# A change to a kernel

A Trainium2 kernel in Tile for eight cores. Each change is traced through the code before it is run; then its result is given, and at the end why.

## The inputs

From the reference program:

~~~python
D_MODEL = 1024
BATCH = 1
SEQ = 256
DEPTH = 2
HEAD_DIM = 64
N_MIXERS = 2
MOBA_HEADS = 16
MOBA_BLOCK = 256
MOBA_TOPK = 3
MOBA_Q_CHUNK = 32
DIL_GROUPS = ((128, 1), (512, 4), (2048, 16))
DIL_HEADS_PER_GROUP = 4
DIL_HEADS = DIL_HEADS_PER_GROUP * len(DIL_GROUPS)
DIL_BLOCK = 128
D_FF = 4 * D_MODEL
ROPE_THETA = 10000.0
LN_EPS = 1e-5
DEEPNORM_ALPHA = (2.0 * DEPTH) ** 0.25
DEEPNORM_BETA = (8.0 * DEPTH) ** -0.25
N_LAYERS_A = (DEPTH + N_MIXERS - 1) // N_MIXERS
N_LAYERS_B = DEPTH // N_MIXERS
kernel_name = "hybrid_moba_dilated_sqrelu_deepnorm"
_drawn_inputs = setup_float32
def setup_float32(seed: int = 0) -> dict:
    key = jax.random.key(0)
    ks = jax.random.split(key, 12)
    f32 = jnp.float32
    moba_w = MOBA_HEADS * HEAD_DIM
    dil_w = DIL_HEADS * HEAD_DIM
    x = jax.random.normal(ks[0], (BATCH, SEQ, D_MODEL), f32)
    moba_w_qkv = jax.random.normal(ks[1], (N_LAYERS_A, D_MODEL, 3 * moba_w), f32) * D_MODEL ** -0.5
    moba_w_o = jax.random.normal(ks[2], (N_LAYERS_A, moba_w, D_MODEL), f32) * (moba_w ** -0.5 * DEEPNORM_BETA)
    dil_w_qkv = jax.random.normal(ks[3], (N_LAYERS_B, D_MODEL, 3 * dil_w), f32) * D_MODEL ** -0.5
    dil_w_o = jax.random.normal(ks[4], (N_LAYERS_B, dil_w, D_MODEL), f32) * (dil_w ** -0.5 * DEEPNORM_BETA)
    mlp_w_in = jax.random.normal(ks[5], (DEPTH, D_MODEL, D_FF), f32) * D_MODEL ** -0.5
    mlp_w_out = jax.random.normal(ks[6], (DEPTH, D_FF, D_MODEL), f32) * (D_FF ** -0.5 * DEEPNORM_BETA)
    ln_mix_g = 1.0 + 0.02 * jax.random.normal(ks[7], (DEPTH, D_MODEL), f32)
    ln_mix_b = 0.02 * jax.random.normal(ks[8], (DEPTH, D_MODEL), f32)
    ln_mlp_g = 1.0 + 0.02 * jax.random.normal(ks[9], (DEPTH, D_MODEL), f32)
    ln_mlp_b = 0.02 * jax.random.normal(ks[10], (DEPTH, D_MODEL), f32)
    return {"x": x, "moba_w_qkv": moba_w_qkv, "moba_w_o": moba_w_o,
            "dil_w_qkv": dil_w_qkv, "dil_w_o": dil_w_o,
            "mlp_w_in": mlp_w_in, "mlp_w_out": mlp_w_out,
            "ln_mix_g": ln_mix_g, "ln_mix_b": ln_mix_b,
            "ln_mlp_g": ln_mlp_g, "ln_mlp_b": ln_mlp_b}
def setup_float32(seed=0):
    import zlib
    import numpy as np
    out = dict(_drawn_inputs(seed))
    spreads = {}
    factors = {}
    for name, (base, spread) in spreads.items():
        noise = np.random.default_rng([zlib.crc32(name.encode()), seed]).standard_normal(out[name].shape)
        drawn = base * np.exp(spread * noise) if base else spread * noise
        out[name] = __import__('jax').numpy.asarray(drawn.astype(out[name].dtype))
    for name, factor in factors.items():
        out[name] = (out[name] * factor).astype(out[name].dtype)
    return out
def setup_inputs():
    return {k: jnp.asarray(v).astype(jnp.bfloat16) for k, v in setup_float32(0).items()}
~~~

## The kernel

This version passes the check below. Parts that the changes do not touch are left out, as marked.

~~~python
import numpy as np
import ml_dtypes
import concourse.bass as bass
from concourse import mybir
BF = mybir.dt.bfloat16
F32 = mybir.dt.float32
ACT = mybir.ActivationFunctionType
ALU = mybir.AluOpType
AX = mybir.AxisListType
ALPHA = float((2.0 * 2) ** 0.25)
EPS = 1e-5
NEG = -1.0e30
D = 1024
def input_shard_spec():
    m = ("core_a", "core_b", "hbm")
    return {
        "mlp_w_in": (None, None, m),
        "mlp_w_out": (None, m, None),
    }
def _tables():
    inv = 1.0 / (10000.0 ** (np.arange(0, 64, 2, dtype=np.float32) / 64))
    ang = np.arange(256, dtype=np.float32)[:, None] * inv[None, :]
    cos, sin = np.cos(ang).T, np.sin(ang).T
    c128 = np.tile(cos, (4, 1))
    s128 = np.concatenate([-sin, sin, -sin, sin], 0)
    ident = np.eye(128)
    perm = np.zeros((128, 128))
# ... lines 28 to 32 left out
    mb = np.zeros((2, 128, 3, 256), np.float32)
# ... lines 34 to 40 left out
    mb = mb[:, :, [0, 2, 1], :].astype(ml_dtypes.bfloat16)
# ... lines 42 to 45 left out
def kernel(tc, ins, outs):
# ... lines 47 to 49 left out
    PE, DV, SC, SP = nc.tensor, nc.vector, nc.scalar, nc.sync
# ... lines 51 to 55 left out
    ET = mybir.EngineType
# ... lines 57 to 60 left out
    ):
        uid = [0]
        def T(shape, dt=BF, name=None):
            uid[0] += 1
            return sb.tile(shape, dt, name=f"{name or 't'}{uid[0]}")
        def PS(bank, shape, dt=F32, name="p"):
            uid[0] += 1
            return pp.tile(shape, dt, name=f"{name}{uid[0]}", offset=2048 * bank)
        def gate(later, earlier):
            tc.add_manual_dep(
                later.ins, earlier.ins.name,
                mybir.DependencyInfo(mybir.DependencyClass.Sync, mybir.DependencyReason.DATA),
                reason="pace the load behind an exchange",
            )
        zero = T([128, 512], BF, "zero")
        DV.memset(zero[:], 0.0)
        scratch = PS(7, [128, 512])
        def warm(n, cols=512):
            for _ in range(n):
                PE.matmul(scratch[:, 0:cols], lhsT=zero[:, 0:128], rhs=zero[:, 0:cols], start=True, stop=True)
# ... lines 81 to 83 left out
        SC.dma_start(out=tabs[:, 0:128], in_=tabs_d[:, 0:128])
        SC.dma_start(out=xs[:, 1, :], in_=x[0, 128:256, :])
        pid = SP.partition_id()
        SC.preload_act_table_set("natural_log_exp_and_others")
        ident, tri = tabs[:, 0:128], tabs[:, 256:384]
        perm_t = T([128, 128], BF, "perm")
        perm = perm_t[:]
# ... lines 91 to 120 left out
        def load_win(l, after, fs=(0, 1)):
            v = ins["mlp_w_in"][l].rearrange("(k p) f -> p k f", p=128)
            for f in fs:
                for i in range(2):
                    sl = slice(f + 4 * i, f + 4 * i + 3, 2)
                    d = SP.dma_start(out=win[l][:, sl, :], in_=v[:, sl, :])
                    gate(d, after)
        def load_wout(l, after, lo=0, hi=4):
            v = ins["mlp_w_out"][l].rearrange("(k p) f -> p k f", p=128)
            for i in range(lo, hi):
                d = SP.dma_start(out=wout[l][:, i, :], in_=v[:, i, :])
                gate(d, after)
# ... lines 133 to 136 left out
        WORD = [(1, 0), (1, 1), (0, 0), (0, 1), (1, 2), (0, 2), (2, 0), (2, 1), (2, 2)]
        def load_wB(lo, hi, after):
            for pos in range(lo, hi):
                t, g = WORD[pos]
                d = SP.dma_start(out=wB[:, :, pos, :], in_=dqkv[:, :, bass.ds(hi64 + 768 * t + 256 * g, 64)])
                gate(d, after)
        mb = T([128, 768], BF, "mb")
# ... lines 144 to 146 left out
        def load_B(after):
            SP.dma_start(
                out=mb[:],
                in_=mb_d[:, :, :, :].rearrange("h q g k -> h q (g k)")[bass.ds(half, 1)].rearrange("h q k -> (h q) k"),
            )
            SP.dma_start(out=woB1[0:64, :, :], in_=dwo[0])
            SP.dma_start(out=woB1[64:128, :, :], in_=dwo[1])
            for b_ in range(2):
                SP.dma_start(out=woB2[64 * b_:64 * b_ + 64, :, :], in_=dwo[2][:, b_::2, :])
# ... lines 156 to 165 left out
        NS = 27
        G = [list(range(8))]
        with tc.collective(replica_groups=G, shared_outs=[t[:] for t in shared], sems=NS) as cc:
            sem_i = [0]
            def xch(dst, src, pat):
                dst, src = (t[:] if not isinstance(t, bass.AP) else t for t in (dst, src))
                s = cc.sems[sem_i[0]]
                sem_i[0] += 1
                kw = dict(rearrange=pat) if pat.split("->")[0].count("S") else dict(repeat=pat)
                inc = cc.remote_dma_broadcast_einops(dst, src, remote_sem=s, **kw)
                cc.wait_inc(s, inc, acquire=[dst])
# ... lines 177 to 200 left out
            def proj(p, w):
                for k in range(8):
                    PE.matmul(p[:], lhsT=w[:, k, :], rhs=xT[:, k, :], start=(k == 0), stop=(k == 7))
# ... lines 204 to 217 left out
            SA = [[PS(2 + 2 * t + h, [128, 128 + 128 * t]) for h in range(2)] for t in range(2)]
            PE.matmul(pQp[:], lhsT=perm, rhs=rawq[:], start=True, stop=True)
            for t in range(2):
                for h in range(2):
                    PE.matmul(SA[t][h][:], lhsT=ident, rhs=tri3[:, 128 * t:128 + 256 * t], start=True, stop=False)
            def rot(dst, raw, pp_, cos, sin, t=None):
                rows, n = raw.shape[0], raw.shape[1]
                t1, t2 = T([rows, n], BF, "t1"), T([rows, n], BF, "t2")
                DV.tensor_mul(t1[:], raw, cos)
                DV.tensor_mul(t2[:], pp_, sin)
                if dst is not None:
                    DV.tensor_add(dst, t1[:], t2[:])
                return t1, t2
# ... lines 231 to 233 left out
            for t in range(2):
                for h in range(2):
                    r0 = 64 * h
                    for i, kp in enumerate(kparts):
                        PE.matmul(SA[t][h][:], lhsT=qr[r0:r0 + 64, 128 * t:128 * t + 128], rhs=kp[r0:r0 + 64, 0:128 + 128 * t], start=False, stop=(i == 1), tile_position=(r0, 0))
            vA = T([128, 2, 128], BF, "vA")
            pV = PS(1, [128, 2, 128])
            for t in range(2):
                for k in range(8):
                    PE.matmul(pV[:, t, :], lhsT=xT[:, k, 128 * t:128 * t + 128], rhs=wv[:, k, :], start=(k == 0), stop=(k == 7))
            nm = T([128, 2, 2], F32, "nm")
            P_ = T([128, 2, 384], BF, "P")
            for t, (a, b) in enumerate(((0, 128), (128, 384))):
                for h in range(2):
                    DV.tensor_reduce(nm[:, h, t:t + 1], SA[t][h][:], axis=AX.X, op=ALU.max, negate=True)
                    SC.activation(P_[:, h, a:b], SA[t][h][:], ACT.Exp, bias=nm[:, h, t:t + 1])
            SC.copy(vA[:], pV[:])
            PTp = [PS(6, [128, 2, 128], BF), PS(0, [128, 2, 128], BF), PS(1, [128, 2, 128], BF)]
            PT = T([128, 6, 128], BF, "PT")
            Zp, Op = [PS(2, [128, 128]), PS(4, [128, 128])], [PS(3, [128, 128]), PS(5, [128, 128])]
            for h in range(2):
                PE.transpose(PTp[0][:, h, :], P_[:, h, 0:128], ident)
            DV.tensor_copy(PT[:, 0:2, :], PTp[0][:])
            warm(1)
            for h in range(2):
                for j in range(2):
                    PE.transpose(PTp[1 + h][:, j, :], P_[:, h, 128 + 128 * j:256 + 128 * j], ident)
                DV.tensor_copy(PT[:, 2 + 2 * h:4 + 2 * h, :], PTp[1 + h][:])
            par = T([128, 4, 2, 256], BF, "par")
            rZ = T([128, 256], F32, "rZ")
            oA_v = oA_s[:].rearrange("p s (h i) -> p h i s", h=2)
            for t in range(2):
                for dst, is_z in ((Zp[t], True), (Op[t], False)):
                    for h in range(2):
                        r0 = 64 * h
                        for j in range(t + 1):
                            blk_i = h if t == 0 else 2 + 2 * h + j
                            lt = ones[:, 0:64] if is_z else vA[:, j, r0:r0 + 64]
                            PE.matmul(dst[r0:r0 + 64, :], lhsT=lt, rhs=PT[:, blk_i, :], start=(j == 0), stop=(j == t), tile_position=(0, r0))
                cs = slice(128 * t, 128 * t + 128)
                SC.activation(rZ[:, cs], Zp[t][:], ACT.Ln)
                SC.activation(rZ[:, cs], rZ[:, cs], ACT.Exp, scale=-1.0)
                lastA = DV.tensor_mul(
                    oA_v[:, t], Op[t][:].rearrange("p (i s) -> p i s", s=8), rZ[:, cs].rearrange("p (i s) -> p i s", s=8)
                )
            xch(oA_r, oA_s, "R p S f -> S p R f")
            for i in range(4):
                p = PS((6, 0, 1, 2)[i], [128, 512])
                PE.matmul(p[:], lhsT=sel[:], rhs=pc[:, i, :, :].rearrange("c l j -> c (l j)"), start=True, stop=True)
                SC.copy(par[:, i, :, :].rearrange("p l j -> p (l j)"), p[:])
            LN_ID = ((0, 0), (1, 0), (0, 1))
            gp = PS(4, [128, 3, 2, 2, 4])
            for n, (kind, li) in enumerate(LN_ID):
                for q in range(2):
                    for f in range(2):
                        PE.matmul(gp[:, n, q, f, :], lhsT=pc[:, 2 * kind + q, li, 128 * f:128 * f + 128], rhs=ident[:, 0:4], start=True, stop=True)
            warm(3)
            load_win(0, lastA)
            aI = T([128, 2, 128], BF, "aI")
            a_hi = float(np.float32(ALPHA).astype(ml_dtypes.bfloat16))
            DV.tensor_scalar_mul(aI[:, 0, :], ident, a_hi)
            DV.tensor_scalar_mul(aI[:, 1, :], ident, ALPHA - a_hi)
            col = T([128, 32], F32, "col")
            DV.tensor_reduce(col[:], ident.rearrange("p (c t) -> p t c", c=4), axis=AX.X, op=ALU.add)
            for c in range(4):
                DV.tensor_scalar_mul(blk[:, 32 * c:32 * c + 32], col[:], 1.0 / D)
            half_v = DV.partition_id() % 2
            half_s = SC.partition_id() % 2
            cosB, sinB = T([128, 256], BF, "cB"), T([128, 256], BF, "sB")
            cosq, sinq = T([128, 128], BF, "cq"), T([128, 128], BF, "sq")
            for d, s_ in ((cosB, cosT), (sinB, sinT)):
                DV.tensor_copy(d[:].rearrange("p (r t) -> p r t", r=8), s_.rearrange("p (t r) -> p r t", r=8))
            for d, s_ in ((cosq, cosT), (sinq, sinT)):
                DV.tensor_copy(d[:].rearrange("p (r i) -> p r i", r=8), s_[:, bass.ds(half_v * 128, 128)].rearrange("p (i r) -> p r i", r=8))
            for n in range(3):
                DV.tensor_copy(gbc[:, n, :, 0:2].rearrange("p (c f) q -> p c f q", f=2), gp[:, n].rearrange("p q f c -> p c f q"))
            ecol, emat = T([128, 1], BF, "ecol"), T([128, 128], BF, "emat")
            DV.tensor_add(ecol[:], ident[:, 2:3], ident[:, 3:4])
            DV.tensor_copy(emat[:], ecol[:].to_broadcast([128, 128]))
            def residual(zs, hprev):
                for f in range(2):
                    for i in range(2):
                        PE.matmul(zs[f][:], lhsT=aI[:, i, :], rhs=hprev[:, 128 * f:128 * f + 128], start=(i == 0), stop=False)
            def stats_mm(p, st):
                for f in range(2):
                    PE.matmul(p, lhsT=blk[:], rhs=st[:, f, :], start=(f == 0), stop=(f == 1))
            def ln_out(zs, st_bank, li, kind, eps_ap, dst):
                st = T([128, 2, 2], F32, "st")
                junk = T([128, 2, 128], BF, "junk")
                p = PS(st_bank, [128, 2])[:]
                for f in range(2):
                    DV.tensor_reduce(st[:, f, 0:1], zs[f][:], axis=AX.X, op=ALU.add)
                    SC.activation(junk[:, f, :], zs[f][:], ACT.Square, accum_out=st[:, f, 1:2])
                stats_mm(p, st)
                nv, lnv, rs = T([128, 1], F32, "nv"), T([128, 1], F32, "lnv"), T([128, 1], F32, "rs")
                DV.tensor_scalar(nv[:], p[:, 0:1], p[:, 0:1], p[:, 1:2], ALU.mult, ALU.subtract)
                SC.activation(lnv[:], nv[:], ACT.Ln, bias=eps_ap, scale=-1.0)
                SC.activation(rs[:], lnv[:], ACT.Exp, scale=-0.5)
                t1 = T([128, 2, 128], F32, "lt1")
                g, b = par[:, 2 * kind, li, :], par[:, 2 * kind + 1, li, :]
                for f in range(2):
                    DV.scalar_tensor_tensor(t1[:, f, :], zs[f][:], p[:, 0:1], g[:, 128 * f:128 * f + 128], ALU.subtract, ALU.mult)
                for f in range(2):
                    fs = slice(128 * f, 128 * f + 128)
                    DV.scalar_tensor_tensor(dst[:, fs], t1[:, f, :], rs[:], b[:, fs], ALU.mult, ALU.add)
            class Fold:
                def __init__(self, n, zs, st_bank, t_banks, eps_ap):
# ... lines 341 to 345 left out
                    zg = T([128, 256], BF, "zg")
                    tp = [PS(b_, [128, 128], BF) for b_ in t_banks]
                    def S(f):
                        DV.tensor_reduce(st[:, f, 0:1], zs[f][:], axis=AX.X, op=ALU.add)
                    def Q(f):
                        SC.activation(junk[:, f, :], zs[f][:], ACT.Square, accum_out=st[:, f, 1:2])
                    def Z(f):
                        fs = slice(128 * f, 128 * f + 128)
                        DV.tensor_mul(zg[:, fs], zs[f][:], self.g[:, fs])
                        PE.transpose(tp[f][:], zg[:, fs], ident)
                    def send(f):
                        e = (SC.copy if f == 0 else DV.tensor_copy)(hT_s[n][f][:].rearrange("p c t -> p (c t)"), tp[f][:])
                        for cp in range(2):
                            xch(hT_r[n][2 * f + cp], hT_s[n][f][:, 2 * cp:2 * cp + 2, :], "R p c t -> S p c R t")
                        return e
                    self.st, self.eps_ap = st, eps_ap
                    def first():
                        Z(0)
                        S(0)
                        Q(0)
                        send(0)
                    def second():
                        Z(1)
                        S(1)
                        Q(1)
                        self.sent = send(1)
                    def both():
                        Z(0)
                        Q(0)
                        Z(1)
                        send(0)
                        S(1)
                        S(0)
                        Q(1)
                        self.sent = send(1)
                    self.first, self.second, self.both = first, second, both
                def scalars(self, want_rs):
                    n = self.n
                    p = scratch[:, 0:2] if self.st_bank is None else PS(self.st_bank, [128, 2])[:]
                    stats_mm(p, self.st)
                    nv, lnv, nm_, rs = (T([128, 1], F32, "lnsc") for _ in range(4))
                    DV.tensor_scalar(nv[:], p[:, 0:1], p[:, 0:1], p[:, 1:2], ALU.mult, ALU.subtract)
                    DV.tensor_scalar_mul(nm_[:], p[:, 0:1], -1.0)
                    DV.tensor_copy(sTx[n][:, :, 0], nm_[:].to_broadcast([128, 4]))
                    SC.activation(lnv[:], nv[:], ACT.Ln, bias=self.eps_ap, scale=-1.0)
                    SC.activation(sTx[n][:, :, 1], lnv[:].to_broadcast([128, 4]), ACT.Exp, scale=0.5)
                    SC.activation(rs[:], lnv[:], ACT.Exp, scale=-0.5)
                    if want_rs:
                        SC.activation(sTx[n][:, :, 2], lnv[:].to_broadcast([128, 4]), ACT.Exp, scale=-0.5)
                        DV.tensor_sub(sTx[n][:, :, 3], rs[:].to_broadcast([128, 4]), sTx[n][:, :, 2])
                    self.nv, self.nm, self.rs = nv, nm_, rs
                def rows(self, bank):
                    n = self.n
                    p = scratch[:, 0:32] if bank is None else PS(bank, [128, 32])[:]
                    PE.matmul(p, lhsT=sTx[n][0:32].rearrange("t c q -> t (c q)"), rhs=ident[0:32, 0:32], start=True, stop=True)
                    e = DV.tensor_copy(rT_s[n][:], p)
                    xch(rT_r[n], rT_s[n], "R p t -> S p R t")
                    return e
                def centred(self):
                    self.t1 = T([128, 256], F32, "ct")
                    for f in range(2):
                        fs = slice(128 * f, 128 * f + 128)
                        DV.scalar_tensor_tensor(self.t1[:, fs], self.zs[f][:], self.nm[:], self.g[:, fs], ALU.add, ALU.mult)
                def h(self, dt):
                    h = T([128, 256], dt, "h")
                    DV.scalar_tensor_tensor(h[:], self.t1[:], self.rs[:], self.b, ALU.mult, ALU.add)
                    return h
            def uv_mm(n, p, w, ks, r):
                for i, k in enumerate(ks):
                    PE.matmul(p[32 * i:32 * i + 32, :], lhsT=gbc[:, n, k, :], rhs=w[:, k, :], start=(r == 0), stop=(r == 1), tile_position=(0, 32 * i))
            def hT_chunk(n, k):
                c, f = k // 2, k % 2
                return hT_r[n][2 * f + c // 2][:, c % 2, :, :].rearrange("p r t -> p (r t)")
            KF = [[0, 2, 4, 6], [1, 3, 5, 7]]
            zA = [PS(3, [128, 128]), PS(5, [128, 128])]
            residual(zA, hx[:])
            for R in range(8):
                for f in range(2):
                    for c in range(4):
                        PE.matmul(zA[f][32 * c:32 * c + 32, :], lhsT=oA_r[:, R, :], rhs=woA[:, R, 256 * c + 128 * f:256 * c + 128 * f + 128], start=False, stop=(R == 7), tile_position=(0, 32 * c))
            def mlp_uv(l, n, bank):
                uvp = PS(bank, [128, 512])
                uv_mm(n, uvp, win[l], KF[0], 0)
                return uvp
            def mlp_fold(l, F, rows_bank, uvp, after_rows=None, after_p=None, nxt=None):
                n = F.n
                uvs = T([128, 512], BF, "uvs")
                F.scalars(False)
                a = T([128, 4, 256], BF, "a")
                up = [PS(b_, [128, 256]) for b_ in (0, 1, 2, 6)]
                def up_mm(j, k):
                    PE.matmul(up[j][:], lhsT=win[l][:, k, 128 * j:128 * j + 128], rhs=hT_chunk(n, k), start=(k == 0), stop=False)
                for k in (0, 2):
                    for j in range(4):
                        up_mm(j, k)
                ge = F.rows(rows_bank)
                F.centred()
                for j in range(4):
                    up_mm(j, 4)
                uv_mm(n, uvp, win[l], KF[1], 1)
                SC.copy(uvs[:], uvp[:])
                for j in range(4):
                    up_mm(j, 6)
                if after_rows:
                    after_rows(ge)
                ve, va, epn = (T([128, 1], F32, "ve") for _ in range(3))
                DV.tensor_scalar(ve[:], F.nv[:], -1.0, F.eps_ap, ALU.mult, ALU.add)
                DV.tensor_scalar_mul(va[:], ve[:], ALPHA)
                DV.tensor_scalar(epn[:], ve[:], ve[:], EPS, ALU.mult, ALU.mult)
                h32 = F.h(F32)
                hs = T([128, 2, 256], BF, "hs")
                DV.tensor_scalar_mul(hs[:, 0, :], h32[:], va[:])
                DV.scalar_tensor_tensor(hs[:, 1, :], h32[:], va[:], hs[:, 0, :], ALU.mult, ALU.subtract)
                rows = rT_r[n][:].rearrange("p r t -> p (r t)")
                for j in range(4):
                    for k in KF[1]:
                        up_mm(j, k)
                    PE.matmul(up[j][:], lhsT=uvs[:, 128 * j:128 * j + 128], rhs=rows, start=False, stop=True)
                    r = T([128, 256], F32, "r")
                    SC.activation(r[:], up[j][:], ACT.Relu)
                    DV.tensor_mul(a[:, j, :], r[:], r[:])
                po = [[PS(b_, [128, 256]) for b_ in bb] for bb in ((4, 5), (3, 0), (6, 4), (5, 3))]
                def mm_out(qs, js):
                    for j in js:
                        for q in qs:
                            f, cp = q // 2, q % 2
                            for ci in range(2):
                                m = 2 * (2 * cp + ci) + f
                                PE.matmul(po[q][ci][:], lhsT=wout[l][:, j, 128 * m:128 * m + 128], rhs=a[:, j, :], start=(j == 0), stop=(j == 3))
                def piece(q):
                    dv = pt_s[l][q][:].rearrange("p s (c t) -> p c s t", c=2)
                    s8_ = lambda ap: ap.rearrange("p (s t) -> p s t", s=8)
                    SC.copy(dv[:, 0], s8_(po[q][0][:]))
                    r = DV.tensor_copy(dv[:, 1], s8_(po[q][1][:]))
                    xch(pt_r[l][q], pt_s[l][q], "R p S f -> S p R f")
                    if after_p:
                        after_p(q, r)
                mm_out([0, 1], range(3))
                for q in range(2):
                    mm_out([q], [3])
                    piece(q)
                zs = [PS(1, [128, 128]), PS(2, [128, 128])]
                for q in range(2, 4):
                    mm_out([q], range(4))
                    piece(q)
                for f in range(2):
                    for i in range(2):
                        PE.matmul(zs[f][:], lhsT=ident, rhs=hs[:, i, 128 * f:128 * f + 128], start=(i == 0), stop=False)
                G_ = Fold(nxt, zs, 0, (6, 4), epn[:]) if nxt else None
                for f in range(2):
                    for cp in range(2):
                        if f == 1 and cp == 0:
                            warm(2)
                        if f == 1 and cp == 1 and G_:
                            G_.first()
                        for R in range(8):
                            PE.matmul(zs[f][64 * cp:64 * cp + 64, :], lhsT=pt_r[l][2 * f + cp][:, R, :], rhs=ident, start=False, stop=(R == 7), tile_position=(0, 64 * cp))
                if G_:
                    G_.second()
                    return G_
                return zs, epn
            F0 = Fold(0, zA, None, (6, 1), epst[:])
            F0.both()
            load_wout(0, F0.sent, 0, 1)
            pre = mlp_uv(0, 0, 4)
            def rows0(ge):
                load_wout(0, ge, 1, 4)
                load_wB(0, 3, ge)
            F1 = mlp_fold(0, F0, None, pre, rows0, lambda q, i: load_wB(*((3, 4), (4, 5), (5, 5), (5, 7))[q], i), nxt=1)
            load_wB(7, 8, F1.sent)
            wBf = wB[:].rearrange("p k b f -> p k (b f)")
            pk = [PS(b_, [128, 256]) for b_ in (6, 4, 5)]
            pv = [PS(1 + t, [128, 192]) for t in range(2)]
            uvp1, uvp2 = PS(5, [128, 384]), PS(2, [128, 192])
            uvk, uvv = T([128, 384], BF, "uvk"), T([128, 192], BF, "uvv")
            def kqproj(i, ks):
                for k in ks:
                    PE.matmul(pk[i][:], lhsT=wBf[:, k, 128 * i:128 * i + 128], rhs=hT_chunk(1, k), start=(k == 0), stop=False)
            rows1 = rT_r[1][:].rearrange("p r t -> p (r t)")
            def kqfin(i):
                PE.matmul(pk[i][:], lhsT=uvk[:, 128 * i:128 * i + 128], rhs=rows1, start=False, stop=True)
            def vmm(t):
                for ki, k in enumerate(KF[0] + KF[1]):
                    PE.matmul(pv[t][:], lhsT=hT_chunk(1, k)[:, 128 * t:128 * t + 128], rhs=wBf[:, k, 384:576], start=(ki == 0), stop=False)
            uv_mm(1, uvp1, wBf[:, :, 0:384], KF[0], 0)
            F1.scalars(True)
            uv_mm(1, uvp1, wBf[:, :, 0:384], KF[1], 1)
            SC.copy(uvk[:], uvp1[:])
            for i in range(2):
                kqproj(i, KF[0])
            ge = F1.rows(0)
            F1.centred()
            h1 = F1.h(BF)
            load_wB(8, 9, ge)
            load_B(ge)
            load_win(1, ge)
            for i in range(2):
                kqproj(i, KF[1])
            kqproj(2, KF[0] + KF[1])
            rsb = PS(3, [128, 256])
            rcp = PS(0, [128, 2])
            kqfin(0)
            PE.matmul(rsb[:], lhsT=emat[:], rhs=rows1, start=True, stop=True)
            kqfin(1)
            kqfin(2)
            for t in range(2):
                PE.matmul(rcp[:, t:t + 1], lhsT=rows1[:, 128 * t:128 * t + 128], rhs=ecol[:], start=True, stop=True)
            own = lambda ap, hv: ap.rearrange("p (r h i) -> p r h i", h=2, r=8)[:, :, bass.ds(hv, 1), :].rearrange("p r h i -> p r (h i)")
            o8 = lambda ap: ap.rearrange("p (r i) -> p r i", r=8)
            rsc = T([128, 2], F32, "rsc")
            cosR, sinR = T([128, 256], BF, "cosR"), T([128, 256], BF, "sinR")
            cosqR, sinqR = T([128, 128], BF, "cosqR"), T([128, 128], BF, "sinqR")
            DV.tensor_mul(cosR[:], cosB[:], rsb[:])
            DV.tensor_mul(sinR[:], sinB[:], rsb[:])
            for d, s_ in ((cosqR, cosq), (sinqR, sinq)):
                DV.tensor_mul(o8(d[:]), o8(s_[:]), own(rsb[:], half_v))
            DV.tensor_copy(rsc[:], rcp[:])
            raw01, rawq1, rawkq = T([128, 256], BF, "raw01"), T([128, 128], BF, "rawq1"), T([128, 256], BF, "rawkq")
            SC.copy(raw01[:], pk[0][:])
            SC.activation(o8(rawq1[:]), own(pk[1][:], half_s), ACT.Copy, scale=0.125)
            pp1, pp2, pp3 = PS(0, [128, 256]), PS(6, [128, 128]), PS(3, [128, 256])
            SB01, SB2 = PS(4, [128, 1024]), PS(6, [128, 256])
            SG = [SB01[:, 0:256], SB01[:, 512:768], SB2[:]]
            vb = T([128, 2, 192], BF, "vB")
            def vfin(t):
                PE.matmul(pv[t][:], lhsT=rows1[:, 128 * t:128 * t + 128], rhs=uvv[:], start=False, stop=True)
                SC.activation(vb[:, t, :], pv[t][:], ACT.Copy, scale=rsc[:, t:t + 1])
            for r in range(2):
                uv_mm(1, uvp2, wBf[:, :, 384:576], KF[r], r)
            PE.matmul(pp1[:], lhsT=perm, rhs=raw01[:], start=True, stop=True)
            SC.activation(rawkq[:], pk[2][:], ACT.Copy, scale=kqs[:])
            PE.matmul(pp2[:], lhsT=perm, rhs=rawq1[:], start=True, stop=True)
            SC.copy(uvv[:], uvp2[:])
            vmm(0)
            PE.matmul(pp3[:], lhsT=perm, rhs=rawkq[:], start=True, stop=True)
            for g, lo in ((0, 0), (1, 512)):
                PE.matmul(SG[g], lhsT=ident, rhs=mb[:, lo:lo + 256], start=True, stop=False)
            vfin(0)
            q01, q2 = T([128, 128], BF, "q01"), T([64, 128], BF, "q2")
            ta = [T([128, 256], BF, "ta"), T([128, 128], BF, "ta"), T([128, 256], BF, "ta")]
            tb = [T([128, 256], BF, "tb"), T([128, 128], BF, "tb"), T([128, 256], BF, "tb")]
            nc.gpsimd.tensor_mul(ta[0][:], raw01[:], cosR[:])
            nc.gpsimd.tensor_mul(ta[2][:], rawkq[:], cosR[:])
            DV.tensor_mul(ta[1][:], rawq1[:], cosqR[:])
            DV.tensor_mul(tb[1][:], pp2[:], sinqR[:])
            DV.tensor_mul(tb[0][:], pp1[:], sinR[:])
            DV.tensor_add(q01[:], ta[1][:], tb[1][:])
            DV.tensor_mul(tb[2][:], pp3[:], sinR[:])
            DV.tensor_add(o8(q2[:]), own(ta[2][64:128, :], half_v), own(tb[2][64:128, :], half_v))
            for g in range(2):
                r0 = 64 * g
                for i, kp in enumerate((ta[0], tb[0])):
                    PE.matmul(SG[g], lhsT=q01[r0:r0 + 64, :], rhs=kp[r0:r0 + 64, :], start=False, stop=(i == 1), tile_position=(r0, 0))
            PE.matmul(SG[2], lhsT=ident, rhs=mb[:, 256:512], start=True, stop=False)
            for i, kp in enumerate((ta[2], tb[2])):
                PE.matmul(SG[2], lhsT=q2[:], rhs=kp[0:64, :], start=False, stop=(i == 1), tile_position=(0, 0))
            vmm(1)
            vfin(1)
            m2, nmB = T([128, 2], F32, "m2"), T([128, 1], F32, "nmB")
            DV.tensor_reduce(m2[:, 0:1], SB01[:].rearrange("p (b k) -> p b k", b=2)[:, :, 0:256], axis=AX.XY, op=ALU.max)
            DV.tensor_reduce(m2[:, 1:2], SB2[:], axis=AX.X, op=ALU.max)
            DV.tensor_reduce(nmB[:], m2[:], axis=AX.X, op=ALU.max, negate=True)
            PB = T([128, 3, 256], BF, "PB")
            PTB = T([128, 3, 2, 128], BF, "PTB")
            for g in range(3):
                SC.activation(PB[:, g, :], SG[g], ACT.Exp, bias=nmB[:])
            warm(2)
            pts = [PS(b_, [128, 2, 128], BF) for b_ in (1, 2, 0)]
            OB, ZB = PS(3, [128, 2, 128]), PS(4, [128, 128])
            for g in range(3):
                for t in range(2):
                    PE.transpose(pts[g][:, t, :], PB[:, g, 128 * t:128 * t + 128], ident)
                DV.tensor_copy(PTB[:, g], pts[g][:])
            for g in range(3):
                for t in range(2):
                    PE.matmul(ZB[:], lhsT=ones[:], rhs=PTB[:, g, t, :], start=(g == 0 and t == 0), stop=(g == 2 and t == 1))
            for g, o, tp in ((0, OB[0:64, 0, :], 0), (1, OB[64:128, 0, :], 64), (2, OB[0:64, 1, :], 0), (2, OB[64:128, 1, :], 64)):
                for t in range(2):
                    PE.matmul(o, lhsT=vb[:, t, 64 * g:64 * g + 64], rhs=PTB[:, g, t, :], start=(t == 0), stop=(t == 1), tile_position=(0, tp))
            rZB = T([128, 128], F32, "rZB")
            SC.activation(rZB[:], ZB[:], ACT.Ln)
            SC.activation(rZB[:], rZB[:], ACT.Exp, scale=-1.0)
            lastB = DV.tensor_mul(
                oB_s[:].rearrange("p s q i -> p q s i"),
                OB[:].rearrange("p q (s i) -> p q s i", s=8),
                rZB[:].rearrange("p (o s i) -> p o s i", o=1, s=8).to_broadcast([128, 2, 8, 16]),
            )
            xch(oB_r, oB_s, "R p S q i -> S p q R i")
            pre = mlp_uv(1, 2, 4)
            zB = [PS(3, [128, 128]), PS(5, [128, 128])]
            F2 = Fold(2, zB, None, (6, 1), epst[:])
            residual(zB, h1[:])
            warm(2)
            oB2 = T([128, 2, 32], BF, "oB2")
            for b_ in range(2):
                hs_ = slice(64 * b_, 64 * b_ + 64)
                DV.tensor_copy(
                    oB2[hs_].rearrange("p a (r i) -> p a r i", r=2),
                    oB_r[hs_, 1].rearrange("p (a b r) i -> p a b r i", b=2, r=2)[:, :, b_],
                )
            for f in range(2):
                wo_in = [(oB_r[:, 0, 2 * hi:2 * hi + 2, :].rearrange("p r i -> p (r i)"), woB1[:, hi, :]) for hi in range(4)]
                wo_in += [(oB2[:, hp, :], woB2[:, hp, :]) for hp in range(2)]
                for n_, (lt, w) in enumerate(wo_in):
                    if f == 1 and n_ == 4:
                        F2.first()
                    for c in range(4):
                        PE.matmul(zB[f][32 * c:32 * c + 32, :], lhsT=lt, rhs=w[:, 256 * c + 128 * f:256 * c + 128 * f + 128], start=False, stop=(n_ == 5), tile_position=(0, 32 * c))
            F2.second()
            load_wout(1, F2.sent, 0, 1)
            zs, epn = mlp_fold(1, F2, None, pre, lambda ge: load_wout(1, ge, 1, 4))
            ln_out(zs, 0, 1, 1, epn[:], y_s[:])
            for i in range(2):
                ps_ = slice(64 * i, 64 * i + 64)
                xch(y_r[ps_], y_s[ps_], "R p f -> S p R f")
        ov = out[0].rearrange("(t r) (c f) -> c t r f", r=8, c=4)
        for c in range(4):
            (SC if c % 2 else SP).dma_start(out=ov[c], in_=y_r[32 * c:32 * c + 32, :, :])
~~~

## The check

Each version is built for the chip and then run in the instruction-level simulator with its race detector on. The run must end, and the outputs must be finite and agree with the reference within bounds. A version can fail by a data race, a semaphore race, a deadlock, NaN or inf, wrong values, a read of memory that it has not written, or a refusal by the build. The simulator fills memory that was never written with NaN and refuses most reads of bytes that still belong to an earlier tile. Tile gives a tile its slot at its first write; tiles of one tag take their slots in the order in which the code first writes them, while other ready work may be reordered; a deadlock over slots is found when the kernel is built.

## Change 1, to the kernel above

~~~diff
--- before.py
+++ after.py
@@ -388,10 +388,13 @@
                     DV.tensor_scalar_mul(nm_[:], p[:, 0:1], -1.0)
                     DV.tensor_copy(sTx[n][:, :, 0], nm_[:].to_broadcast([128, 4]))
                     SC.activation(lnv[:], nv[:], ACT.Ln, bias=self.eps_ap, scale=-1.0)
+                    if want_rs:
+                        SC.activation(rs[:], lnv[:], ACT.Exp, scale=-0.5)
+                        SC.activation(sTx[n][:, :, 2], lnv[:].to_broadcast([128, 4]), ACT.Exp, scale=-0.5)
                     SC.activation(sTx[n][:, :, 1], lnv[:].to_broadcast([128, 4]), ACT.Exp, scale=0.5)
-                    SC.activation(rs[:], lnv[:], ACT.Exp, scale=-0.5)
-                    if want_rs:
-                        SC.activation(sTx[n][:, :, 2], lnv[:].to_broadcast([128, 4]), ACT.Exp, scale=-0.5)
+                    if not want_rs:
+                        SC.activation(rs[:], lnv[:], ACT.Exp, scale=-0.5)
+                    else:
                         DV.tensor_sub(sTx[n][:, :, 3], rs[:].to_broadcast([128, 4]), sTx[n][:, :, 2])
                     self.nv, self.nm, self.rs = nv, nm_, rs
                 def rows(self, bank):
@@ -423,25 +426,27 @@
                 for f in range(2):
                     for c in range(4):
                         PE.matmul(zA[f][32 * c:32 * c + 32, :], lhsT=oA_r[:, R, :], rhs=woA[:, R, 256 * c + 128 * f:256 * c + 128 * f + 128], start=False, stop=(R == 7), tile_position=(0, 32 * c))
+            warm(2)
             def mlp_uv(l, n, bank):
                 uvp = PS(bank, [128, 512])
                 uv_mm(n, uvp, win[l], KF[0], 0)
                 return uvp
-            def mlp_fold(l, F, rows_bank, uvp, after_rows=None, after_p=None, nxt=None):
+            def mlp_fold(l, F, rows_bank, uvp, after_rows=None, after_p=None, nxt=None, fill=0, gap=None):
                 n = F.n
                 uvs = T([128, 512], BF, "uvs")
                 F.scalars(False)
+                warm(fill)
                 a = T([128, 4, 256], BF, "a")
                 up = [PS(b_, [128, 256]) for b_ in (0, 1, 2, 6)]
                 def up_mm(j, k):
                     PE.matmul(up[j][:], lhsT=win[l][:, k, 128 * j:128 * j + 128], rhs=hT_chunk(n, k), start=(k == 0), stop=False)
-                for k in (0, 2):
+                for j in range(4):
+                    up_mm(j, 0)
+                ge = F.rows(rows_bank)
+                F.centred()
+                for k in (2, 4):
                     for j in range(4):
                         up_mm(j, k)
-                ge = F.rows(rows_bank)
-                F.centred()
-                for j in range(4):
-                    up_mm(j, 4)
                 uv_mm(n, uvp, win[l], KF[1], 1)
                 SC.copy(uvs[:], uvp[:])
                 for j in range(4):
@@ -494,12 +499,13 @@
                 G_ = Fold(nxt, zs, 0, (6, 4), epn[:]) if nxt else None
                 for f in range(2):
                     for cp in range(2):
-                        if f == 1 and cp == 0:
-                            warm(2)
-                        if f == 1 and cp == 1 and G_:
+                        if f == 1 and cp == 0 and G_:
+                            warm(1)
                             G_.first()
                         for R in range(8):
                             PE.matmul(zs[f][64 * cp:64 * cp + 64, :], lhsT=pt_r[l][2 * f + cp][:, R, :], rhs=ident, start=False, stop=(R == 7), tile_position=(0, 64 * cp))
+                if gap:
+                    gap()
                 if G_:
                     G_.second()
                     return G_
@@ -510,14 +516,19 @@
             pre = mlp_uv(0, 0, 4)
             def rows0(ge):
                 load_wout(0, ge, 1, 4)
-                load_wB(0, 3, ge)
-            F1 = mlp_fold(0, F0, None, pre, rows0, lambda q, i: load_wB(*((3, 4), (4, 5), (5, 5), (5, 7))[q], i), nxt=1)
-            load_wB(7, 8, F1.sent)
+                load_wB(0, 4, ge)
             wBf = wB[:].rearrange("p k b f -> p k (b f)")
+            uvk, uvv = T([128, 384], BF, "uvk"), T([128, 192], BF, "uvv")
+            def gap0():
+                uvp1 = PS(5, [128, 384])
+                for r in range(2):
+                    uv_mm(1, uvp1, wBf[:, :, 0:384], KF[r], r)
+                SC.copy(uvk[:], uvp1[:])
+            F1 = mlp_fold(0, F0, None, pre, rows0, lambda q, i: load_wB(*((4, 5), (5, 6), (6, 6), (6, 8))[q], i), nxt=1, fill=2, gap=gap0)
+            load_wB(8, 9, F1.sent)
             pk = [PS(b_, [128, 256]) for b_ in (6, 4, 5)]
             pv = [PS(1 + t, [128, 192]) for t in range(2)]
-            uvp1, uvp2 = PS(5, [128, 384]), PS(2, [128, 192])
-            uvk, uvv = T([128, 384], BF, "uvk"), T([128, 192], BF, "uvv")
+            uvp2 = PS(2, [128, 192])
             def kqproj(i, ks):
                 for k in ks:
                     PE.matmul(pk[i][:], lhsT=wBf[:, k, 128 * i:128 * i + 128], rhs=hT_chunk(1, k), start=(k == 0), stop=False)
@@ -527,88 +538,87 @@
             def vmm(t):
                 for ki, k in enumerate(KF[0] + KF[1]):
                     PE.matmul(pv[t][:], lhsT=hT_chunk(1, k)[:, 128 * t:128 * t + 128], rhs=wBf[:, k, 384:576], start=(ki == 0), stop=False)
-            uv_mm(1, uvp1, wBf[:, :, 0:384], KF[0], 0)
             F1.scalars(True)
-            uv_mm(1, uvp1, wBf[:, :, 0:384], KF[1], 1)
-            SC.copy(uvk[:], uvp1[:])
             for i in range(2):
                 kqproj(i, KF[0])
             ge = F1.rows(0)
             F1.centred()
             h1 = F1.h(BF)
-            load_wB(8, 9, ge)
             load_B(ge)
             load_win(1, ge)
             for i in range(2):
                 kqproj(i, KF[1])
-            kqproj(2, KF[0] + KF[1])
+            kqproj(2, KF[0])
             rsb = PS(3, [128, 256])
-            rcp = PS(0, [128, 2])
-            kqfin(0)
             PE.matmul(rsb[:], lhsT=emat[:], rhs=rows1, start=True, stop=True)
             kqfin(1)
+            kqfin(0)
+            kqproj(2, KF[1])
             kqfin(2)
-            for t in range(2):
-                PE.matmul(rcp[:, t:t + 1], lhsT=rows1[:, 128 * t:128 * t + 128], rhs=ecol[:], start=True, stop=True)
             own = lambda ap, hv: ap.rearrange("p (r h i) -> p r h i", h=2, r=8)[:, :, bass.ds(hv, 1), :].rearrange("p r h i -> p r (h i)")
             o8 = lambda ap: ap.rearrange("p (r i) -> p r i", r=8)
-            rsc = T([128, 2], F32, "rsc")
-            cosR, sinR = T([128, 256], BF, "cosR"), T([128, 256], BF, "sinR")
-            cosqR, sinqR = T([128, 128], BF, "cosqR"), T([128, 128], BF, "sinqR")
-            DV.tensor_mul(cosR[:], cosB[:], rsb[:])
-            DV.tensor_mul(sinR[:], sinB[:], rsb[:])
-            for d, s_ in ((cosqR, cosq), (sinqR, sinq)):
-                DV.tensor_mul(o8(d[:]), o8(s_[:]), own(rsb[:], half_v))
-            DV.tensor_copy(rsc[:], rcp[:])
             raw01, rawq1, rawkq = T([128, 256], BF, "raw01"), T([128, 128], BF, "rawq1"), T([128, 256], BF, "rawkq")
+            rowq = T([128, 128], BF, "rowq")
+            SC.activation(o8(rawq1[:]), own(pk[1][:], half_s), ACT.Copy, scale=0.125)
             SC.copy(raw01[:], pk[0][:])
-            SC.activation(o8(rawq1[:]), own(pk[1][:], half_s), ACT.Copy, scale=0.125)
+            SC.activation(rawkq[:], pk[2][:], ACT.Copy, scale=kqs[:])
+            SC.copy(o8(rowq[:]), own(rows1, half_s))
             pp1, pp2, pp3 = PS(0, [128, 256]), PS(6, [128, 128]), PS(3, [128, 256])
-            SB01, SB2 = PS(4, [128, 1024]), PS(6, [128, 256])
-            SG = [SB01[:, 0:256], SB01[:, 512:768], SB2[:]]
+            SB01, SB2 = PS(4, [128, 512]), PS(6, [128, 256])
+            SG = [SB01[:, 0:256], SB01[:, 256:512], SB2[:]]
             vb = T([128, 2, 192], BF, "vB")
-            def vfin(t):
-                PE.matmul(pv[t][:], lhsT=rows1[:, 128 * t:128 * t + 128], rhs=uvv[:], start=False, stop=True)
-                SC.activation(vb[:, t, :], pv[t][:], ACT.Copy, scale=rsc[:, t:t + 1])
+            PE.matmul(pp2[:], lhsT=perm, rhs=rawq1[:], start=True, stop=True)
+            PE.matmul(pp1[:], lhsT=perm, rhs=raw01[:], start=True, stop=True)
+            mbv = mb[:].rearrange("p (g k) -> p g k", g=3)
+            PE.matmul(SB01[:].rearrange("p (g k) -> p g k", g=2), lhsT=ident, rhs=mbv[:, 0:3:2, :], start=True, stop=False)
             for r in range(2):
                 uv_mm(1, uvp2, wBf[:, :, 384:576], KF[r], r)
-            PE.matmul(pp1[:], lhsT=perm, rhs=raw01[:], start=True, stop=True)
-            SC.activation(rawkq[:], pk[2][:], ACT.Copy, scale=kqs[:])
-            PE.matmul(pp2[:], lhsT=perm, rhs=rawq1[:], start=True, stop=True)
             SC.copy(uvv[:], uvp2[:])
-            vmm(0)
             PE.matmul(pp3[:], lhsT=perm, rhs=rawkq[:], start=True, stop=True)
-            for g, lo in ((0, 0), (1, 512)):
-                PE.matmul(SG[g], lhsT=ident, rhs=mb[:, lo:lo + 256], start=True, stop=False)
-            vfin(0)
+            sct = scratch[:, 0:3]
+            for t in range(2):
+                PE.matmul(sct[:, t:t + 1], lhsT=rows1[:, 128 * t:128 * t + 128], rhs=ecol[:], start=True, stop=True)
+            PE.matmul(sct[:, 2:3], lhsT=rowq[:], rhs=ecol[:], start=True, stop=True)
+            cosR, sinR = T([128, 256], BF, "cosR"), T([128, 256], BF, "sinR")
             q01, q2 = T([128, 128], BF, "q01"), T([64, 128], BF, "q2")
-            ta = [T([128, 256], BF, "ta"), T([128, 128], BF, "ta"), T([128, 256], BF, "ta")]
-            tb = [T([128, 256], BF, "tb"), T([128, 128], BF, "tb"), T([128, 256], BF, "tb")]
+            ta = [T([128, 256], BF, "ta"), T([128, 128], BF, "ta"), T([128, 256], BF, "ta"), T([128, 128], BF, "ta")]
+            tb = [T([128, 256], BF, "tb"), T([128, 128], BF, "tb"), T([128, 256], BF, "tb"), T([128, 128], BF, "tb")]
+            lo, hi_ = slice(0, 64), slice(64, 128)
+            DV.tensor_mul(cosR[:], cosB[:], rsb[:])
             nc.gpsimd.tensor_mul(ta[0][:], raw01[:], cosR[:])
-            nc.gpsimd.tensor_mul(ta[2][:], rawkq[:], cosR[:])
-            DV.tensor_mul(ta[1][:], rawq1[:], cosqR[:])
-            DV.tensor_mul(tb[1][:], pp2[:], sinqR[:])
+            DV.tensor_mul(sinR[:], sinB[:], rsb[:])
+            nc.gpsimd.tensor_mul(ta[2][lo], rawkq[lo], cosR[lo])
+            DV.tensor_mul(ta[1][:], rawq1[:], cosq[:])
+            DV.tensor_mul(tb[1][:], pp2[:], sinq[:])
+            DV.tensor_add(q01[:], ta[1][:], tb[1][:])
             DV.tensor_mul(tb[0][:], pp1[:], sinR[:])
-            DV.tensor_add(q01[:], ta[1][:], tb[1][:])
-            DV.tensor_mul(tb[2][:], pp3[:], sinR[:])
-            DV.tensor_add(o8(q2[:]), own(ta[2][64:128, :], half_v), own(tb[2][64:128, :], half_v))
+            DV.tensor_mul(o8(ta[3][hi_]), own(rawkq[hi_], half_v), o8(cosq[hi_]))
+            DV.tensor_mul(o8(tb[3][hi_]), own(pp3[hi_], half_v), o8(sinq[hi_]))
+            DV.tensor_add(q2[:], ta[3][hi_], tb[3][hi_])
+            DV.tensor_mul(tb[2][lo], pp3[lo], sinR[lo])
+            rsc, nrsq = T([128, 3], F32, "rsc"), T([128, 1], F32, "nrsq")
+            DV.tensor_copy(rsc[:], sct)
+            DV.tensor_scalar_mul(nrsq[:], rsc[:, 2:3], -1.0)
             for g in range(2):
                 r0 = 64 * g
                 for i, kp in enumerate((ta[0], tb[0])):
-                    PE.matmul(SG[g], lhsT=q01[r0:r0 + 64, :], rhs=kp[r0:r0 + 64, :], start=False, stop=(i == 1), tile_position=(r0, 0))
+                    PE.matmul(SG[g], lhsT=q01[r0:r0 + 64, :], rhs=kp[r0:r0 + 64, :], start=False, stop=(g == 1 and i == 1), tile_position=(r0, 0))
             PE.matmul(SG[2], lhsT=ident, rhs=mb[:, 256:512], start=True, stop=False)
+            vmm(0)
             for i, kp in enumerate((ta[2], tb[2])):
-                PE.matmul(SG[2], lhsT=q2[:], rhs=kp[0:64, :], start=False, stop=(i == 1), tile_position=(0, 0))
+                PE.matmul(SG[2], lhsT=q2[:], rhs=kp[lo, :], start=False, stop=(i == 1), tile_position=(0, 0))
             vmm(1)
-            vfin(1)
+            for t in range(2):
+                PE.matmul(pv[t][:], lhsT=rows1[:, 128 * t:128 * t + 128], rhs=uvv[:], start=False, stop=True)
+                SC.activation(vb[:, t, :], pv[t][:], ACT.Copy, scale=rsc[:, t:t + 1])
             m2, nmB = T([128, 2], F32, "m2"), T([128, 1], F32, "nmB")
-            DV.tensor_reduce(m2[:, 0:1], SB01[:].rearrange("p (b k) -> p b k", b=2)[:, :, 0:256], axis=AX.XY, op=ALU.max)
+            DV.tensor_reduce(m2[:, 0:1], SB01[:], axis=AX.X, op=ALU.max)
             DV.tensor_reduce(m2[:, 1:2], SB2[:], axis=AX.X, op=ALU.max)
-            DV.tensor_reduce(nmB[:], m2[:], axis=AX.X, op=ALU.max, negate=True)
+            DV.tensor_scalar(nmB[:], m2[:, 0:1], m2[:, 1:2], nrsq[:], ALU.max, ALU.mult)
             PB = T([128, 3, 256], BF, "PB")
             PTB = T([128, 3, 2, 128], BF, "PTB")
             for g in range(3):
-                SC.activation(PB[:, g, :], SG[g], ACT.Exp, bias=nmB[:])
+                SC.activation(PB[:, g, :], SG[g], ACT.Exp, bias=nmB[:], scale=rsc[:, 2:3])
             warm(2)
             pts = [PS(b_, [128, 2, 128], BF) for b_ in (1, 2, 0)]
             OB, ZB = PS(3, [128, 2, 128]), PS(4, [128, 128])
~~~

### Trace

1. Hunks in order.
 - `scalars`: the ScalarE Exp order; `rs` and column 2 of `sTx[n]` are now written before column 1.
 - `mlp_fold`: `warm(2)` before it, `warm(fill)` after `F.scalars` (scratch, bank 7), and `F.rows` moves ahead of `up_mm` for k=2.
 - zs loop: `G_.first()` moves to f=1, cp=0; `gap()` runs before `G_.second()`.
 - Layer-0 call: the `load_wB` ranges shift; `gap0` writes `uvp1` (bank 5) and `uvk`.
 - Mixer B: `rcp`, `cosqR` and `sinqR` go; `rowq`, `sct`, `nrsq`, `ta[3]` and `tb[3]` come. `SB01` shrinks from 1024 to 512 fp32 columns, and one matmul writes both masks. The query's LayerNorm scale moves into the Exp.

2. `scalars`. With `want_rs` True: `lnv`, `rs`, column 2, column 1, then `tensor_sub` of `rs` and column 2 into column 3. With False: `lnv`, column 1, `rs`. Each value is written before its read, and `rows` reads `sTx` afterwards. Closed.

3. `warm(2)` after `F.scalars`. For F0, `p = scratch[:, 0:2]`, and DVE reads it for `nv` and `nm_`. The warm matmuls overwrite columns 0 to 511 of that same tile, so Tile orders them behind those reads. `centred` uses `self.nm`, in SBUF. `F.rows` then writes `scratch[:, 0:32]` with start=True and copies it out. Harmless.

4. Order of `up_mm`. For each j the first call is k=0 with start=True; then 2, 4, 6, then 1, 3, 5, 7 and the `uvs` matmul with stop=True. Each `up[j]` has its own bank (0, 1, 2, 6). All eight k appear once.

5. Does `G_.first()` read an unfinished `zs[0]`? At f=1, cp=0 both halves of f=0 have run R=0..7 with stop at R=7, after the residual matmuls. `first` touches `zs[0]` only. Its `tp[0]` is bank 6, last held by `po[2][0]`, which `piece(2)` has read. The exchange order is still four pieces, two sends of f=0, then two of f=1, so semaphore numbering is unchanged and the `xch` count with it. The early send does not depend on the f=1 arrivals.

6. `gap0`. It reads `wBf[:, :, 0:384]`, positions 0 to 5. `rows0` loads 0..3, q=0 loads 4, q=1 loads 5, q=2 loads none, q=3 loads 6 and 7; `load_wB(8, 9, F1.sent)` completes 6..8 before `vmm`. Every position is loaded once and before its reader. `uvp1` is in bank 5, last held by `po[3][0]`, read in `piece(3)`. `pk[2]` takes bank 5 only after `SC.copy(uvk[:], uvp1[:])`. `wBf` and `uvk` are bound before the call.

7. Is there a slot cycle in bank 3? `rsb` and `pp3` share it, and `PE.matmul(pp3[:], ...)` is now traced before `DV.tensor_mul(cosR[:], cosB[:], rsb[:])` and the `sinR` product. `pp3` must wait until both reads are done. Those reads need only `rsb`, `cosB` and `sinB`, and nothing ahead of them on DVE needs `pp3`; `tb[3]` and `tb[2]` come later. PE waits for DVE, without a return edge. No deadlock follows.

8. Other banks. `pp2` takes bank 6 after `SC.copy(raw01[:], pk[0][:])`. `SB01` takes bank 4 after the `rawq1` read of `pk[1]`. `SB2` takes bank 6 after `tb[1]` reads `pp2`. `uvp2` takes bank 2 after `F1.centred`, and `pv[1]` follows the `uvv` copy. These close.

9. Arithmetic of the query scale. `rowq` holds the own half of `rows1` in the order of `rawq1`. `sct[:, 2:3]` is `rowq.T @ ecol`, giving that query's rs on its partition. Scores stay without the query's rs; Exp gets `scale=rsc[:, 2:3]` and bias max(m2)·(−rs). With rs positive this is the softmax shift, and a mask of −1e30, if `NEG` is its value, remains hugely negative and finite. How `mb` is filled is partly left out. `mbv[:, 0:3:2, :]` selects blocks 0 and 2, formerly offsets 0 and 512, so g=0 and g=1 keep their masks. `q2` adds two operands that both start at partition 64, so the quadrants agree. `tensor_scalar` takes two fp32 pointer scalars, a legal pair. GpSimd touches only SBUF (`raw01`, `rawkq`, `cosR`, `ta`).

10. `sct`. Three one-column matmuls with start=True write columns 0, 1, 2 of bank 7. Each clears bits, not data, so earlier columns survive. The later `warm(2)` is ordered behind `DV.tensor_copy(rsc[:], sct)`.

11. Score accumulation in `SB01`. The old tile was [128, 1024] fp32 = 4096 bytes: g=0 at byte 0, bank 4; g=1 at column 512, byte 2048, bank 5. The new tile is 512 × 4 = 2048 bytes, exactly bank 4: g=0 in bytes 0 to 1023, g=1 in bytes 1024 to 2047. Are the has_written bits sound? The mask matmul has start=True over all 512 columns and sets them; the four score matmuls use start=False and add. The sums are right if the writes take turns.

12. Do they take turns? The loop gives:
 - g=0, i=0: `q01[0:64]`, `tile_position=(0, 0)`, bank 4, columns 0..255.
 - g=0, i=1: the same row tile.
 - g=1, i=0: `q01[64:128]`, `tile_position=(64, 0)`, bank 4, columns 256..511.
 - g=1, i=1: row tile 64 again.
 Each has K=64, so g=0 occupies array rows 0-63 and g=1 rows 64-127. Between the second and third there is no needed wait: g=1 uses `q01`, `ta[0]` and `tb[0]`, which g=0 already awaited. The Trainium skill's tensor engine page says matmuls in distinct row groups run concurrently, starting about 4 ns apart. Its PSUM page says two TensorE writes from different row tiles into one bank × quadrant collide, and that software must keep them apart.

13. Does anything order the pair? Both are on PE, and for two TensorE instructions Tile supplies queue order only, which does not cover different row tiles. Disjoint columns do not help, since the conflict is by bank and quadrant; both outputs cover all 128 partitions of bank 4. The K=128 mask matmul comes before them, so it does not separate g=0 from g=1. In the old code the two groups sat in banks 4 and 5, and `SA[t][h]` likewise has a bank per h. The conflict stands between the g=0, i=1 and g=1, i=0 matmuls.

14. Remaining places. `SG[2]` uses only row tile 0 in bank 6, after a full-height mask. The `uv_mm` and `zs` writes use column tiles of different partitions, which may share a bank. `vb` reads `rsc[:, t:t + 1]` after its copy. No second fault appears.

15. Forecast: slots, loads and values close, while step 13 leaves two row tiles writing one PSUM bank with nothing ordering them. A PSUM bank conflict is expected first; the doubt is whether the check models concurrent row tiles. If it does not, the run should pass.

Verdict before the run: it fails with a data race (chance of passing: 27 in 100).

### Result

The version failed with a data race.

~~~text
concourse.bass_interp.WorkerRaceCondition: Worker process crashed during simulation: 1 (exit code 1), 2 (exit code 1), 3 (exit code 1), 4 (exit code 1), 5 (exit code 1), 6 (exit code 1), 7 (exit code 1), 8 (exit code 1)
Worker 1 raised bass_rust.PsumBankConflict: PSUM bank conflict (core 0): PE WRITE(p191_846) and the earlier PE WRITE(p191_846) both use PSUM bank 4, partitions 0-31, and nothing orders them: the earlier instruction is PE instruction #710 and engine PE is only synchronized with PE instructions through #680. PSUM collision: two Tensor Engine matmuls from different row tiles (stationary operands at SBUF partitions 0 and 64, tiling mode 64x128) write the same PSUM bank quadrant (partitions 0-127 and 0-127) without ordering. The PE array runs different row tiles of one tiling mode concurrently; on  [cut]
Prior Instruction I-894 :  PE Matmult wait:S[DVE_88]>=90 out=[dt.float32@p191_846_set:[[512, 128], [1, 256]]] in=[dt.bfloat16@tb202_873_set:[[256, 64], [1, 256]], dt.bfloat16@q01196_867_set:[[128, 64], [1, 128]]] start_tensor_calc=False stop_tensor_calc=False tile_size=(64, 128) tile_position=(0, 0) ldweights=False  layer=timed_kernel
Current Instruction I-895 :  PE Matmult out=[dt.float32@p191_846_set+256:[[512, 128], [1, 256]]] in=[dt.bfloat16@ta198_869_set+16384:[[256, 64], [1, 256]], dt.bfloat16@q01196_867_set+8192:[[128, 64], [1, 128]]] start_tensor_calc=False stop_tensor_calc=False tile_size=(64, 128) tile_position=(64, 0) ldweights=False  layer=timed_kernel
Prior Instruction Traceback:
File "kernel.py", line 605, in kernel
PE.matmul(SG[g], lhsT=q01[r0:r0 + 64, :], rhs=kp[r0:r0 + 64, :], start=False, stop=(g == 1 and i == 1), tile_position=(r0, 0))
~~~

## Trying a fix

Steps 12 and 13 found it. I-894 is g=0, i=1 (`tb[0]`, row tile 0); I-895 is g=1, i=0 (`ta[0]`, row tile 64, offset 256). Both write `SB01` (p191_846) in bank 4. The message is cut after "concurrently; on".

~~~diff
--- before.py
+++ after.py
@@ -565,11 +565,12 @@
             SC.copy(o8(rowq[:]), own(rows1, half_s))
             pp1, pp2, pp3 = PS(0, [128, 256]), PS(6, [128, 128]), PS(3, [128, 256])
-            SB01, SB2 = PS(4, [128, 512]), PS(6, [128, 256])
-            SG = [SB01[:, 0:256], SB01[:, 256:512], SB2[:]]
+            SB01, SB2 = PS(4, [128, 1024]), PS(6, [128, 256])
+            SG = [SB01[:, 0:256], SB01[:, 512:768], SB2[:]]
             vb = T([128, 2, 192], BF, "vB")
             PE.matmul(pp2[:], lhsT=perm, rhs=rawq1[:], start=True, stop=True)
             PE.matmul(pp1[:], lhsT=perm, rhs=raw01[:], start=True, stop=True)
             mbv = mb[:].rearrange("p (g k) -> p g k", g=3)
-            PE.matmul(SB01[:].rearrange("p (g k) -> p g k", g=2), lhsT=ident, rhs=mbv[:, 0:3:2, :], start=True, stop=False)
+            for g in range(2):
+                PE.matmul(SG[g], lhsT=ident, rhs=mbv[:, 2 * g, :], start=True, stop=False)
             for r in range(2):
                 uv_mm(1, uvp2, wBf[:, :, 384:576], KF[r], r)
@@ -603,5 +604,5 @@
                 r0 = 64 * g
                 for i, kp in enumerate((ta[0], tb[0])):
-                    PE.matmul(SG[g], lhsT=q01[r0:r0 + 64, :], rhs=kp[r0:r0 + 64, :], start=False, stop=(g == 1 and i == 1), tile_position=(r0, 0))
+                    PE.matmul(SG[g], lhsT=q01[r0:r0 + 64, :], rhs=kp[r0:r0 + 64, :], start=False, stop=(i == 1), tile_position=(r0, 0))
             PE.matmul(SG[2], lhsT=ident, rhs=mb[:, 256:512], start=True, stop=False)
             vmm(0)
@@ -613,5 +614,5 @@
                 SC.activation(vb[:, t, :], pv[t][:], ACT.Copy, scale=rsc[:, t:t + 1])
             m2, nmB = T([128, 2], F32, "m2"), T([128, 1], F32, "nmB")
-            DV.tensor_reduce(m2[:, 0:1], SB01[:], axis=AX.X, op=ALU.max)
+            DV.tensor_reduce(m2[:, 0:1], SB01[:].rearrange("p (b k) -> p b k", b=2)[:, :, 0:256], axis=AX.XY, op=ALU.max)
             DV.tensor_reduce(m2[:, 1:2], SB2[:], axis=AX.X, op=ALU.max)
             DV.tensor_scalar(nmB[:], m2[:, 0:1], m2[:, 1:2], nrsq[:], ALU.max, ALU.mult)
~~~

Column 512 starts bank 5, so row tiles 0 and 64 write different banks, each with its own mask and closing matmul. The maximum skips the unwritten columns. `SB01` must now also wait for `rawkq` to read `pk[2]` in bank 5; that read needs only `kqfin(2)`, earlier on PE, so no slot cycle appears. The softmax scale rework and the earlier exchange remain untested to the end, which leaves moderate doubt. Chance of passing: 84 in 100.

The patched version passed the check.

The patched version ended clean: both score groups in separate banks remove the conflict, and the rest of the change runs to the end with right values. It was not run on a chip. The patch cures the fault but gives up the one-bank `SB01` and the single mask matmul, and makes the masks wait for `rawkq`. The forecast's "that read needs only `kqfin(2)`" is false: the `rawkq` activation also reads `kqs`.

## Why change 1 failed

The deciding rule stands in the message and in the Trainium skill's PSUM page: different row tiles may not write one bank × quadrant at once, and software must order them. Before the change, `SG[1]` at column 512 kept the two groups in separate banks.

A chip would be harmed too: the skill page reports, as measured, error 1004 at four or more fp32 columns per matmul, and these write 256.

The trace in hindsight. Steps 12 and 13 decided it, and both hold. Step 11's byte count (2048, halves of 1024) and its accumulation bits recount correctly.

The first run settles step 15's doubt, "whether the check models concurrent row tiles": it does. The patched version's pass agrees with step 14, which found no second fault. Step 9 left open how `mb` is filled and whether `NEG` is its mask value; the lines that would show it are left out.

To carry over. When two matmuls write one PSUM bank, compare the row position in `tile_position`: if they are of one tiling mode, their row tiles differ and their outputs share a 32-partition quadrant, they need separate banks, or a wait or an explicit drain between them, whatever columns they write.
